# A change to a kernel

A Trainium2 kernel in raw Bass for eight cores. Each change is traced through the code before it is run; then its result is given, and at the end why.

## The inputs

From the reference program:

~~~python
D_MODEL = 1024
BATCH = 1
SEQ = 1024
DEPTH = 1
DEC_BATCH = 1
DEC_SEQ = 512
PAST_LEN = 128
GRID_W = 64
HEAD_DIM = 64
ATTN_HEADS = 8
ATTN_KV_HEADS = 2
ATTN_GROUP = ATTN_HEADS // ATTN_KV_HEADS
ATTN_WIDTH = ATTN_HEADS * HEAD_DIM
KV_WIDTH = ATTN_KV_HEADS * HEAD_DIM
Q_BLOCK = 128
ROPE_THETA = 10000.0
RWKV_HEADS = 8
RWKV_HEAD = 64
RWKV_WIDTH = RWKV_HEADS * RWKV_HEAD
DECAY_LORA = 64
AAA_LORA = 64
GATE_LORA = 128
N_DIR = 2
LNX_EPS = 64e-5
N_BRANCH = 2
D_FF = ((-(-8 * D_MODEL // 3) + 255) // 256) * 256
NORM_EPS = 1e-6
OFF_Q = 0
OFF_K = OFF_Q + ATTN_WIDTH
OFF_V = OFF_K + KV_WIDTH
OFF_R = OFF_V + KV_WIDTH
OFF_RK = OFF_R + RWKV_WIDTH
OFF_RV = OFF_RK + RWKV_WIDTH
OFF_WD = OFF_RV + RWKV_WIDTH
OFF_AD = OFF_WD + N_DIR * DECAY_LORA
OFF_GD = OFF_AD + N_DIR * AAA_LORA
OFF_GATE = OFF_GD + GATE_LORA
IN_COLS = OFF_GATE + N_BRANCH * D_MODEL
SHIFT_COLS = OFF_GATE - OFF_R
kernel_name = "hybrid_axial_gqa_rwkv7_bidir_encoder"
_drawn_inputs = setup_inputs
def setup_inputs(seed: int = 0) -> dict:
    key = jax.random.key(seed)
    ks = jax.random.split(key, 32)
    nrm = lambda k, shape, s: jax.random.normal(k, shape, jnp.float32) * s
    gain = lambda k, shape: 1.0 + 0.05 * jax.random.normal(k, shape, jnp.float32)
    L = DEPTH
    return {
        "x_prompt": nrm(ks[0], (BATCH, SEQ, D_MODEL), 1.0),
        "x_sample": nrm(ks[1], (DEC_BATCH, DEC_SEQ, D_MODEL), 1.0),
        "ln_mix_pre": gain(ks[2], (L, D_MODEL)),
        "ln_mix_post": gain(ks[3], (L, D_MODEL)),
        "ln_ffn_pre": gain(ks[4], (L, D_MODEL)),
        "ln_ffn_post": gain(ks[5], (L, D_MODEL)),
        "w_in": nrm(ks[6], (L, D_MODEL, IN_COLS), D_MODEL ** -0.5),
        "q_gain": gain(ks[7], (L, HEAD_DIM)),
        "k_gain": gain(ks[8], (L, HEAD_DIM)),
        "shift_mu": jax.random.uniform(ks[9], (L, SHIFT_COLS), jnp.float32),
        "w0": jax.random.uniform(ks[10], (L, N_DIR, RWKV_WIDTH), jnp.float32, -6.0, 0.0),
        "w_up": nrm(ks[11], (L, N_DIR, DECAY_LORA, RWKV_WIDTH), 0.5 * DECAY_LORA ** -0.5),
        "a0": nrm(ks[12], (L, N_DIR, RWKV_WIDTH), 0.2),
        "a_up": nrm(ks[13], (L, N_DIR, AAA_LORA, RWKV_WIDTH), 0.2 * AAA_LORA ** -0.5),
        "g_up": nrm(ks[14], (L, GATE_LORA, RWKV_WIDTH), GATE_LORA ** -0.5),
        "k_k": 0.85 + nrm(ks[15], (L, RWKV_WIDTH), 0.05),
        "k_a": gain(ks[16], (L, RWKV_WIDTH)),
        "r_k": nrm(ks[17], (L, RWKV_HEADS, RWKV_HEAD), 0.1),
        "lnx_w": gain(ks[18], (L, RWKV_WIDTH)),
        "lnx_b": nrm(ks[19], (L, RWKV_WIDTH), 0.01),
        "w_branch": nrm(ks[20], (L, N_BRANCH, ATTN_WIDTH, D_MODEL), ATTN_WIDTH ** -0.5),
        "w_out": nrm(ks[21], (L, D_MODEL, D_MODEL), D_MODEL ** -0.5),
        "w_ffn_in": nrm(ks[22], (L, D_MODEL, 2 * D_FF), D_MODEL ** -0.5),
        "w_ffn_out": nrm(ks[23], (L, D_FF, D_MODEL), D_FF ** -0.5),
    }
def setup_inputs(seed=0):
    import zlib
    import numpy as np
    out = dict(_drawn_inputs(seed))
    spreads = {}
    factors = {'q_gain': 8.0, 'k_gain': 8.0, 'w_up': 2.75, 'lnx_b': 26.205, 'k_k': 3.248, 'lnx_w': 3.169}
    for name, (base, spread) in spreads.items():
        noise = np.random.default_rng([zlib.crc32(name.encode()), seed]).standard_normal(out[name].shape)
        drawn = base * np.exp(spread * noise) if base else spread * noise
        out[name] = __import__('jax').numpy.asarray(drawn.astype(out[name].dtype))
    for name, factor in factors.items():
        out[name] = (out[name] * factor).astype(out[name].dtype)
    return out
~~~

## The kernel

This version passes the check below. Parts that the changes do not touch are left out, as marked.

~~~python
from contextlib import ExitStack
import numpy as np
import concourse.bass as bass
from concourse import mybir
F32 = mybir.dt.float32
F32R = mybir.dt.float32r
ALU = mybir.AluOpType
ACT = mybir.ActivationFunctionType
AX = mybir.AxisListType
P = 128
CORES = 8
D = 1024
KD = D // P
N_PROMPT, N_SAMPLE = 1024, 512
TB = 256
NB = N_PROMPT // TB
NPRE = NB - 1
PRE = NPRE * TB
N = PRE + TB
HALO = TB + 2
# ... lines 21 to 25 left out
GROUPS = 2
# ... lines 27 to 29 left out
PAIRS = KW
D_FF = 2816
KF = D_FF // P
EPS = 1e-6
# ... lines 34 to 41 left out
NB_IN = len(BLOCKS)
# ... lines 43 to 58 left out
class Steps:
    def __init__(self, sem, rounds):
        self.sem, self.at, self.ends, n = sem, {}, [], 0
        self.order = []
        for r, names in enumerate(rounds):
            for name in names:
                n += 1
                self.at[r, name] = n
# ... lines 67 to 69 left out
    def value(self, rnd, name):
        return self.at[rnd, name]
# ... lines 72 to 81 left out
class Scaled:
    def __init__(self, a, spare):
        self.spare = spare
        self.pre = spare[:, 0:PAIRS * 3 * PRE].rearrange("p (a c n) -> p a c n", a=PAIRS, c=3)
# ... lines 86 to 92 left out
class Constants:
    def __init__(self, a):
        self.par, self.sel = a.sb("par", [P, NPAR, PAIRS]), a.sb("sel", [P, NSEL])
        self.hs, self.id, self.ones = (a.sb(m, [P, P]) for m in ("hs", "id", "ones"))
# ... lines 97 to 99 left out
    def load(self, sp, at, const_in):
        for tile, name in ((self.hs, "headsum"), (self.id, "ident"), (self.par, "par"), (self.sel, "select")):
            sp.dma_start(tile[:], at[name]).then_inc(const_in, 16)
        for tile, name in zip(self.ln[1:], self.NORMS[1:]):
            sp.dma_start(tile[:], at[name]).then_inc(const_in, 16)
    NORMS = ("ln_mix_pre", "ln_mix_post", "ln_ffn_pre", "ln_ffn_post")
    LOADED = (4 + len(NORMS) - 1) * 16
class Preparation:
    def __init__(self, engines, sync_start, finished, PR, work):
        self.sync, self.pool, self.act, self.dve, self.pe = engines
        self.sync_start, self.finished, self.PR, self.work = sync_start, finished, PR, work
PIECES = 14
def preparation(a, sem, kind, const, scaled, at, uT, wd_s, ad_s, gd_s, lora_ready, stored, bonus_s=None, gt_s=None, lent=None):
# ... lines 113 to 115 left out
    W = 2 * TB if OWN else PRE
    par_s, rkh_s, ka1_s, sel_s, hs_s, id_s, ones_s = (
        const.par, const.rkh, const.ka1, const.sel, const.hs, const.id, const.ones)
# ... lines 119 to 122 left out
    work = tile("work", [P, 6 * W])
    kk_s, t_s, sig_s, al_s, cum_s, kd_s = (work[:, i * W:(i + 1) * W] for i in range(6))
    if OWN:
        sq_s, er_s = lent["sq"], a.sb("er", [P, W])
    else:
        sq_s = kd_s
# ... lines 129 to 136 left out
    units = lambda pre, own: [own if OWN else pre] * NU
    dve_prep = Steps(sem("dve_prep"), units(
        ["kkraw", "cum", "mid", "end", "clamp", "invert", "spread", "kk", "kfac", "centre", "before", "xa", "xb", "xk"],
        ["kkraw", "cum", "mid", "end", "clamp", "invert", "spread", "kk", "kfac", "centre", "before", "kb", "rb",
# ... lines 141 to 154 left out
    def load_up(sp, u):
        if u:
            sp.wait_ge(pe_prep.sem, pe_prep.value(u - 1, "xg" if OWN else "xa"))
        sp.dma_start(up_s[:, :, :], at["up_own" if OWN else "up_pre"][u]).then_inc(up_in, 16)
# ... lines 159 to 179 left out
    def act_piece(act, u, piece):
# ... lines 181 to 193 left out
                act.wait_ge(dve_prep.sem, dve_prep.value(u - 1, "before"))
# ... lines 195 to 203 left out
        if piece == 2:
            dve_did("kkraw")
            done(act.activation(sq_s[:, 0:one], kk_s[:, 0:one], ACT.Square), "square")
        if piece == 3:
            pe_did("sumsq")
            done(act.activation(nrm_s[:, 0:one // HD], PR[:, 0:one // HD], ACT.Sqrt), "norm")
            if OWN:
                pe_did("xg")
                done(act.activation(gt_s[:, p, :], PR[:, 2 * TB:3 * TB], ACT.Copy), "g")
        if piece == 6:
            pe_did("turnv")
            c0 = SLOTS_PRE if OWN else 0
            done(act.activation(scaled.vt[:, p, c0:c0 + one // P, :].rearrange("p a b -> p (a b)"),
                                PR[:, 0:one], ACT.Copy), "vt")
        if piece == 8:
            dve_did("before")
            if OWN:
                for name, tile, srcs in (("er", er_s, ((cum_s, -C), (sig_s, C))),
# ... lines 222 to 225 left out
                    for d, (src, scale) in enumerate(srcs):
                        t = slice(d * TB, (d + 1) * TB)
                        ins = act.activation(tile[:, t], src[:, t], ACT.Exp, scale=scale)
                    done(ins, name)
            else:
                done(act.activation(ea_s[:, :], sig_s[:, :], ACT.Exp, scale=-C), "ea")
                done(act.activation(eb_s[:, :], cum_s[:, :], ACT.Exp, scale=C), "eb")
            if OWN:
                for tile in (scaled.mid, scaled.end):
                    act.activation(tile[:, p, :, :], tile[:, p, :, :], ACT.Exp, scale=-C).then_inc(exps_done, 1)
            else:
                for tile in (mid_s, end_s):
                    act.activation(tile[:, p, :], tile[:, p, :], ACT.Exp, scale=-C).then_inc(exps_done, 1)
# ... lines 239 to 253 left out
    def dve_piece(dve, u, piece):
# ... lines 255 to 270 left out
        else:
            mid, end = mid_s[:, p, :], end_s[:, p, :]
            each = both = lambda tile: tile[:, :]
            out = lambda name: scaled.pre[:, p, "abk".index(name), :]
# ... lines 275 to 286 left out
        if piece == 3:
# ... lines 288 to 290 left out
            done(dve.tensor_tensor(end, chunks(cum_s)[:, :, P - 1], midc_s[:, 0:w // P], ALU.subtract), "end")
            dve.tensor_copy(mid, midc_s[:, 0:w // P])
        if piece == 4:
# ... lines 294 to 297 left out
            done(dve.reciprocal(nrm_s[:, 0:n], nrm_s[:, 0:n]), "invert")
            mine("invert")
# ... lines 300 to 309 left out
        if piece == 7:
            done(dve.tensor_tensor(chunks(cum_s), chunks(cum_s),
                                   midc_s[:, 0:w // P].unsqueeze(2).broadcast_to([P, w // P, P]), ALU.subtract),
                 "centre")
            mine("centre")
            done(dve.tensor_tensor(sig_s[:, 0:w], cum_s[:, 0:w], sig_s[:, 0:w], ALU.subtract), "before")
        if piece == 9 and OWN:
# ... lines 317 to 319 left out
            done(dve.tensor_tensor(sq_s[:, 0:TB], kd_s[:, 0:TB], kd_s[:, TB:2 * TB], ALU.add), "kb")
            mine("kb")
            dve.wait_ge(r_in, 16 * (u + 1))
            done(dve.scalar_tensor_tensor(out=sq_s[:, 0:TB], in0=r_s[:, :], scalar=rkh_s[:, p:p + 1],
                                          in1=sq_s[:, 0:TB], op0=ALU.mult, op1=ALU.mult), "rb")
# ... lines 325 to 344 left out
    def pe_piece(pe, u, piece):
# ... lines 346 to 366 left out
        if piece == 3:
            act_did("al")
            act_did("square")
            for c, t in enumerate(pieces):
                mm = pe.matmul(PR[:, 2 * c:2 * c + 2], sq_s[:, t], hs_s[:, 0:P:HD], start=True, stop=True)
# ... lines 372 to 385 left out
        if piece == 10 and OWN:
            pe.wait_ge(dve_prep.sem, dve_prep.value(u, "rb"))
            act_did("g")
            done(pe.matmul(PR[:, 2 * TB:3 * TB], hs_s[:, :], sq_s[:, 0:TB], start=True, stop=True), "sumrb")
# ... lines 390 to 392 left out
    return Preparation((sync_piece, pool_piece, act_piece, dve_piece, pe_piece), sync_start, finished, PR, work)
def project(nc, const, uT, scaled, wd_s, ad_s, k_att, br_s, gt_s, at):
    ctx = ExitStack()
    with ctx:
        a = Arena(nc, ctx, "pr")
        sem = lambda name: ctx.enter_context(nc.semaphore("pr_" + name))
        QK, QUARTERS = 2, KD // 2
        BANKS = 6
        h_hi, h_lo = (a.sb(n, [P, KD, NB, HALO], F32R) for n in ("h_hi", "h_lo"))
        rms = a.sb("rms", [P, NB, HALO])
        ln_s = const.ln[0]
        mu_s, mu1, muh = (a.sb(n, [P, NB_IN]) for n in ("mu", "mu1", "muh"))
        eps_s = a.sb("eps", [P, 1])
        w_s = [a.sb(f"w{i}", [P, KD * P]) for i in range(2)]
        w_hi = [a.sb(f"whi{i}", [P, KD, P], F32R) for i in range(2)]
        w_lo = [a.sb(f"wlo{i}", [P, KD, P], F32R) for i in range(2)]
        u_s = [a.sb(f"u{i}", [P, NB, HALO]) for i in range(2)]
        z_s = br_s[:, :, :].rearrange("p (i g) n -> p i g n", i=2)
        t_s = gt_s
        RING = 3
        sq_s = z_s[:, :, :, :].rearrange("p i g n -> p (i g n)")[:, 0:RING * QK * HALO].rearrange(
# ... lines 414 to 420 stand in the diff
        w_hi_ready, w_lo_ready = sem("w_hi_ready"), sem("w_lo_ready")
        product_done, u_scaled, neighbours, middles, mixed = (
            sem(m) for m in ("product_done", "u_scaled", "neighbours", "middles", "mixed"))
        tanh_done, z_stored = sem("tanh_done"), [sem(f"z_stored{i}") for i in range(2)]
        rstd_stored = sem("rstd_stored")
        first = lambda b: NPRE if b in OWN_BLOCKS else 0
        PRODUCTS = [(b, g) for b in range(NB_IN) for g in range(first(b), NB)]
        at_product = {bg: i for i, bg in enumerate(PRODUCTS)}
        products_to = lambda b: at_product[b, NB - 1] + 1
        split_view = lambda tile: tile[:, :].rearrange("p (k n) -> p k n", k=KD)
        z_of = lambda b: {B_WD: wd_s, B_AD: ad_s, B_K: k_att}.get(b)
        STORED = [b for b in range(NB_IN) if z_of(b) is None]
        def z_tile(b):
            tile = z_s[:, b % 2, :, :] if z_of(b) is None else z_of(b).rearrange("p (g n) -> p g n", g=NB)
            return tile[:, first(b):NB, :]
        def wait_stored(eng, b):
            eng.wait_ge(z_stored[b % 2], 16 * sum(i % 2 == b % 2 for i in STORED if i <= b))
        def wait_lora(pe):
            pe.wait_ge(const_in, const.LOADED)
            pe.wait_ge(tanh_done, 1)
# ... lines 441 to 447 stand in the diff
            for n, (b, g) in enumerate(PRODUCTS):
                begin(b, g)
                if n:
                    end(*PRODUCTS[n - 1])
                u, beside = divmod(n - START, BESIDE)
                for i in range(PIECES):
                    if 0 <= u < PAIRS and AFTER[i] == beside:
                        piece(u, i)
            end(*PRODUCTS[-1])
        def nothing(*_):
            pass
        with nc.Block() as block:
            @block.sync
            def _(sp):
                def load(b):
                    if b >= 2:
                        sp.wait_ge(w_lo_ready, b - 1)
                    sp.dma_start(w_s[b % 2][:, :], at["w_in"][b]).then_inc(w_loaded[b % 2], 16)
                def begin(b, g):
                    if g == first(b) and b + 2 < NB_IN:
                        load(b + 2)
                def end(b, g):
                    if b == 0 and g == NB - 1:
                        sp.wait_ge(rstds, NB)
                        sp.dma_start(const.rstd_own, rms[:, NB - 1, 1:TB + 1]).then_inc(rstd_stored, 16)
                    if g == NB - 1 and z_of(b) is None:
                        sp.wait_ge(mixed, b + 1)
                        place = uT[b][:, first(b) * TB:N]
# ... lines 476 to 492 stand in the diff
                walk(begin, end, lambda u, i: pre.sync(sp, u, i))
                for i in range(2):
                    wait_stored(sp, max(b for b in STORED if b % 2 == i))
                sp.wait_ge(rstd_stored, 16)
            @block.gpsimd
            def _(pool):
                def end(b, g):
                    if g == NB - 1:
                        u = u_s[b % 2][:, first(b):NB, :]
                        pool.wait_ge(u_scaled, products_to(b))
# ... lines 503 to 515 stand in the diff
                def split(b):
                    act.wait_ge(w_loaded[b % 2], 16 * (b // 2 + 1))
                    if b >= 2:
                        act.wait_ge(product_done, products_to(b - 2))
                    act.activation(w_hi[b % 2][:, :, :], split_view(w_s[b % 2]), ACT.Copy).then_inc(w_hi_ready, 1)
                def begin(b, g):
                    if g == first(b) and b + 1 < NB_IN:
                        split(b + 1)
                def end(b, g):
                    if g < NB - 1:
                        return
                    act.wait_ge(u_scaled, products_to(b))
                    if z_of(b) is None and any(i < b and i % 2 == b % 2 for i in STORED):
                        wait_stored(act, b - 2)
                    act.activation(z_tile(b), u_s[b % 2][:, first(b):NB, 1:TB + 1], ACT.Copy, scale=mu1[:, b:b + 1])\
                        .then_inc(middles, 1)
# ... lines 532 to 549 stand in the diff
                def split(b):
                    dve.wait_ge(w_hi_ready, b + 1)
                    if b >= 2:
                        dve.wait_ge(product_done, products_to(b - 2))
                    dve.tensor_tensor(w_lo[b % 2][:, :, :], split_view(w_s[b % 2]), w_hi[b % 2][:, :, :].bitcast(F32),
                                      ALU.subtract).then_inc(w_lo_ready, 1)
                def begin(b, g):
                    if g == first(b) and b + 1 < NB_IN:
                        split(b + 1)
                def end(b, g):
                    n = at_product[b, g]
                    dve.wait_ge(product_done, n + 1)
                    if b >= 2 and g == first(b):
                        dve.wait_ge(mixed, b - 1)
                        dve.wait_ge(middles, b - 1)
                    if b == 0:
                        dve.wait_ge(rstds, g + 1)
                    dve.tensor_tensor(u_s[b % 2][:, g, :], u_ps[n % BANKS][:, 0:HALO], rms[:, g, :], ALU.mult)\
                        .then_inc(u_scaled, 1)
                    if g == NB - 1:
                        dve.wait_ge(middles, b + 1)
                        dve.wait_ge(neighbours, b + 1)
# ... lines 572 to 592 stand in the diff
                dve.wait_ge(par_ready, 1)
                walk(begin, end, lambda u, i: pre.dve(dve, u, i))
            @block.tensor
            def _(pe):
                def sum_squares(g):
                    for n in range(g * QUARTERS, (g + 1) * QUARTERS):
                        pe.wait_ge(squares, n + 1)
                        if g >= 2:
                            pe.wait_ge(stds, g - 1)
                        for k in range(QK):
                            mm = pe.matmul(pre.PR[:, g % 2 * 512:g % 2 * 512 + HALO], const.ones[:, :], sq_s[:, n % RING, k, :],
                                           start=n % QUARTERS == 0 and k == 0, stop=n % QUARTERS == QUARTERS - 1 and k == QK - 1)
                        mm.then_inc(sums, 1)
                def begin(b, g):
                    n = at_product[b, g]
                    if b == 0:
                        sum_squares(g)
                        pe.wait_ge(h_lo_ready, KD * (g + 1))
                    if g == first(b):
# ... lines 612 to 614 left out
                    product(pe, u_ps[n % BANKS][:, 0:HALO],
                            (lambda k: w_hi[b % 2][:, k, :], lambda k: w_lo[b % 2][:, k, :]),
                            (lambda k: h_hi[:, k, g, :], lambda k: h_lo[:, k, g, :]), KD).then_inc(product_done, 1)
                pe.wait_ge(ones_in, 16)
                walk(begin, nothing, lambda u, i: pre.pe(pe, u, i))
def attend_and_prepare(nc, const, first_tiles, banks, begin, scaled, br_s, gt_s, wd_s, ad_s, k_att, uT, at):
    ctx = ExitStack()
    with ctx:
        a = Arena(nc, ctx, "at")
        sem = lambda name: ctx.enter_context(nc.semaphore("at_" + name))
# ... lines 625 to 639 left out
        after = 3 * TB + P
        mx = [first_tiles.small[:, after + i * NI:after + (i + 1) * NI].rearrange("p (t g) -> p t g", g=NG) for i in U2]
        rms_s = [a.sb(f"rms{u}", [P, NT, 2]) for u in U2]
        g_s, swap_s, eps_s = a.sb("g", [P, GROUPS]), first_tiles.small[:, 3 * TB:3 * TB + P], a.sb("eps", [P, 1])
# ... lines 644 to 651 left out
        own = preparation(Arena(nc, ctx, "po"), lambda name: ctx.enter_context(nc.semaphore("po_" + name)), "own",
                          const, scaled, at, uT, wd_s, ad_s, gd_s, wait_lora, lambda sp, b: None, br_s[:, KW:2 * KW, :], gt_s,
                          first_tiles.lent(banks))
        hs_s, id_s = const.hs, const.id
        q_in = sem("q_in")
        eps_set, squares, sums, roots, spread, norms, turned, normed = (
            sem(m) for m in ("eps_set", "squares", "sums", "roots", "spread", "norms", "turned", "normed"))
# ... lines 659 to 680 left out
        def walk(prep, attend, start):
            work = [(u, piece) for u in range(PAIRS) for piece in range(PIECES)]
            done = 0
            for i, step in enumerate(ATTEND):
                attend(*step)
                while done < len(work) and done < (i - NORMED) * len(work) / (PREPARED - NORMED):
                    prep(*work[done])
# ... lines 688 to 696 left out
        with nc.Block() as block:
            @block.sync
            def _(sp):
                sp.dma_start(qk_s[1], uT[B_Q[0]]).then_inc(q_in, 16)
                for tile, src in ((g_s, at["gains"]), (swap_s, at["swap"])):
                    sp.dma_start(tile[:, :], src).then_inc(turn_in, 16)
                for u in U2:
                    for tile, src in ((cos_s, at["cos"]), (sin_s, at["sin"])):
                        sp.dma_start(tile[u], src[u]).then_inc(tables_in[u], 16)
# ... lines 706 to 708 left out
                for tile, rows in ((qu_s, "q_rows"), (ku_s, "k_rows")):
                    sp.dma_start(tile[HD:P, :], at[rows]).then_inc(rows_in, 16)
# ... lines 711 to 714 left out
            def _(pool):
                for u in U2:
                    pool.dma_start(va[u][:, :, HD:P], at["valid"].rearrange("p (t n) -> p t n", t=NT)).then_inc(va_set, 16)
# ... lines 718 to 724 left out
            def _(act):
                act.wait_ge(eps_set, 1)
                def attend(what, u, *i):
                    if what == "norm":
                        if u:
                            act.wait_ge(q_in, 16)
                        act.activation(o_s[u], qk_s[u], ACT.Square).then_inc(squares, 1)
                        act.wait_ge(sums, u + 1)
                        act.activation(rms_s[u][:, :, :].rearrange("p t h -> p (t h)"), first[:, u * TG:u * TG + NT * 2],
                                       ACT.Sqrt, scale=1.0 / HD, bias=eps_s[:, :]).then_inc(roots, 1)
# ... lines 735 to 737 left out
                    if what == "heads":
                        for m, (tile, hi, ps) in enumerate(((ku_s, k_hi, second), (qu_s, q_hi, third))):
                            act.wait_ge(headed, u * 2 + m + 1)
                            act.activation((tile if u else hi)[0:HD, :], ps[0:HD, :], ACT.Copy).then_inc(kept if u else hi_ready, 1)
                    if what == "parts":
                        act.wait_ge(shifted, u * NI)
                        act.wait_ge(kept, 2)
                        for tile, hi in ((ku_s, k_hi), (qu_s, q_hi)):
                            act.activation(hi[0:HD, :], tile[0:HD, :], ACT.Copy).then_inc(hi_ready, 1)
                    if what == "shift":
                        kt = i[0]
                        for g in range(NG):
# ... lines 750 to 752 left out
                            act.activation(e_s[:, kt, g * TG:(g + 1) * TG], bank(second, g), ACT.Exp, scale=SCALE)\
# ... lines 754 to 756 left out
            def _(dve):
                dve.memset(eps_s[:, :], EPS).then_inc(eps_set, 1)
                def attend(what, u, *i):
                    if what == "norm":
                        dve.wait_ge(roots, u + 1)
                        dve.reciprocal(rms_s[u][:, :, :], rms_s[u][:, :, :]).then_inc(norms, 1)
# ... lines 763 to 766 left out
                    if what == "turn" and u == 0:
                        dve.wait_ge(turn_in, 32)
                        dve.wait_ge(rows_in, 32)
                        for tile, rows, scale in ((q_hi, qu_s, 1.0), (k_hi, ku_s, 1.0), (q_lo, qu_s, 0.0), (k_lo, ku_s, 0.0)):
                            ins = dve.tensor_scalar(tile[HD:P, :], rows[HD:P, :], scale, None, ALU.mult)
# ... lines 772 to 781 left out
                    if what == "heads" and u == 0:
                        for m, (ps, hi, lo) in enumerate(((second, k_hi, k_lo), (third, q_hi, q_lo))):
                            dve.wait_ge(hi_ready, m + 1)
                            dve.tensor_tensor(lo[0:HD, :], ps[0:HD, :], hi[0:HD, :].bitcast(F32), ALU.subtract).then_inc(lo_ready, 1)
# ... lines 786 to 791 left out
                    if what == "parts":
                        for m, (x, hi, lo) in enumerate(((ku_s, k_hi, k_lo), (qu_s, q_hi, q_lo))):
                            dve.wait_ge(hi_ready, u * 2 + m + 1)
                            dve.tensor_tensor(lo[0:HD, :], x[0:HD, :], hi[0:HD, :].bitcast(F32), ALU.subtract)\
# ... lines 796 to 808 left out
                    if what == "normal":
# ... lines 810 to 814 left out
                        dve.reciprocal(rec, bank(third, g)[HD:P, :]).then_inc(norm_step, 1)
# ... lines 816 to 824 left out
            def _(pe):
                def attend(what, u, *i):
                    if what == "norm":
                        pe.wait_ge(squares, u + 1)
# ... lines 829 to 831 left out
                        mm.then_inc(sums, 1)
# ... lines 833 to 841 left out
                    if what == "heads":
# ... lines 843 to 846 left out
                        for m, (ps, heads) in enumerate(((second, [(half(u), t, t) for t in parts]), (third, of_q))):
# ... lines 848 to 851 left out
                            for rows, src, dst in heads:
                                pe.matmul(ps[0:HD, dst], id_s[:, rows], cos_s[m][:, src], start=True, stop=False)
                                mm = pe.matmul(ps[0:HD, dst], swap_s[:, rows], sin_s[m][:, src], start=False, stop=True)
# ... lines 855 to 906 left out
BLOCK = 16
NBLK = P // BLOCK
# ... lines 909 to 913 left out
class First:
    def __init__(self, a):
# ... lines 916 to 919 left out
        self.qu, self.ku, self.vals, self.small, self.sq_up, self.work = (
# ... lines 921 to 924 left out
    def lent(self, banks):
        tiles = {m: self.small[:, i * TB:(i + 1) * TB] for i, m in enumerate("kvr")}
        tiles["sq"], tiles["up"] = self.sq_up[:, 0:TB], self.sq_up[:, TB:TB + NUP_OWN * P].rearrange("p (a n) -> p a n", n=P)
        return dict(tiles, work=self.work, PR=banks)
# ... lines 929 to 936 left out
def recurrence(nc, ctx, const, y_s, S_own, ring, scaled, first, banks, blocks_a, blocks_z, fetch_end, at):
    sem = lambda name: ctx.enter_context(nc.semaphore("rw_" + name))
    D2 = R2 = range(2)
    PP = PAIRS // 2
    ROUNDS = [("pre", pp, s) for pp in range(PP) for s in range(SLOTS_PRE)]
# ... lines 942 to 957 left out
    hs_s, id_s = const.hs, const.id
# ... lines 959 to 971 left out
    def x(r, d, name, q=slice(0, P)):
# ... lines 973 to 976 left out
        return scaled.pre[q, pair_of(r, d), "abk".index(name), cols]
    TABLES = 16 * 2
    tables_in, masks_in, zeroed, entered, fetched = (
        sem(m) for m in ("tables_in", "masks_in", "zeroed", "entered", "fetched"))
    rounds = lambda pre, own_: [own_ if own(r) else pre for r in range(NR)]
# ... lines 982 to 1042 left out
    def place(m, d, rr, h):
        at = ((2 * d + rr) * 2 + h) * NBLK
        return slice(at, at + NBLK)
# ... lines 1046 to 1061 left out
    def send_solution(sp, m, part):
        if part == len(STEPS) - 1:
# ... lines 1064 to 1075 left out
            for rr in range(2):
                for d in D2:
                    src = blocks_z[m, d, rr].rearrange("h b (j i) -> (b j) h i", i=BLOCK)
                    sp.dma_start(Zc_s[rr][:, 2 * d:2 * d + 2, :], src).then_inc(z_in, 16)
# ... lines 1080 to 1158 left out
    def load_masks(sp):
        for tile, src in ((causal_s, at["causal"].rearrange("d a p n -> p d a n")), (same_s, at["same_block"]), (eye_s, at["eye"])):
            sp.dma_start(tile[:], src).then_inc(masks_in, 16)
# ... lines 1162 to 1165 left out
    def run():
        with ExitStack() as stage:
# ... lines 1168 to 1172 left out
            T = [[a.sb(f"T{i}{d}", [P, 2 * P]) for d in D2] for i in R2]
# ... lines 1174 to 1178 left out
            with nc.Block() as block:
                @block.sync
                def _(sp):
                    for d in D2:
                        sp.dma_start(level_s[:, d, :, :], at["levels"][d].rearrange("l p n -> p l n")).then_inc(tables_in, 16)
                    def scan(r, n):
                        if r == FETCH_AT and n == 0:
                            sp.wait_ge(pe_scan.sem, pe_scan.whole(PP * SLOTS_PRE))
                            fetch_end(sp, fetched)
                            sp.dma_start(spare_parts(scaled.spare)[3][1], const.rstd_own).then_inc(fetched, 16)
# ... lines 1189 to 1204 left out
                def _(act):
                    def turn(r, what):
                        if what == "bk":
# ... lines 1208 to 1210 left out
                            act_turn.done(act.activation(bk_s[r % SZ][:, :, :, :].rearrange("p a b n -> p (a b n)"),
                                                         FR[1][:, :], ACT.Copy), r, "bk")
                        if what == "X":
# ... lines 1214 to 1216 left out
                            act_turn.done(act.activation(X[r % SZ][:, :, :].rearrange("p a n -> p (a n)"), FR[0][:, :],
                                                         ACT.Copy), r, "X")
                    def level(m, n, part):
                        if part == "Z":
                            for i in R2:
                                for d in D2:
                                    act.wait_ge(pe_level.sem, pe_level.value(m, f"Z{n}_{i}{d}"))
                                    act_level.done(act.activation(Z[(2 * m + i) % SZ][:, d, :], INV[i][d][:, 0:2 * P], ACT.Copy),
                                                   m, f"Z{n}_{i}{d}")
                    def scan(r, n):
                        for d in D2:
                            if n == 0:
                                act.wait_ge(pe_scan.sem, pe_scan.value(r, f"p_{d}"))
                                act_scan.done(act.activation(p_s[d][:, :], SN[d][:, 0:P], ACT.Copy), r, f"p_{d}")
                            if n == 1:
                                act.wait_ge(pe_scan.sem, pe_scan.value(r, f"u_{d}"))
                                act_scan.done(act.activation(u_s[d][:, :], SN[d][:, P:2 * P], ACT.Copy), r, f"u_{d}")
                            if n == 4 and goes_on(r):
                                p, s = pair_of(r, d), step_of(r)
                                act.wait_ge(pe_scan.sem, pe_scan.value(r, f"ys_{d}"))
                                for h in range(2):
                                    q = half(h)
                                    scale = scaled.between[q, p, d:d + 1] if own(r) else scaled.keep[q, p, s:s + 1]
                                    ins = act.activation(S(r, d)[q, q], SN[d][q, q], ACT.Copy, scale=scale)
# ... lines 1241 to 1416 left out
FETCHED = 4
def spare_parts(spare):
    x, sq = (spare[:, i * KD * TB:(i + 1) * KD * TB].rearrange("p (k n) -> p k n", k=KD) for i in range(2))
    at = 2 * KD * TB
    w = [spare[:, at + i * KD * P:at + (i + 1) * KD * P] for i in range(FETCHED)]
    at += FETCHED * KD * P
    return x, sq, w, [spare[:, at + i * TB:at + (i + 1) * TB] for i in range(4)]
def fetch(sp, spare, at, fetched):
    x, _, w, (_, rstd, *_) = spare_parts(spare)
    sp.dma_start(x, at["xT_own"]).then_inc(fetched, 16)
    for j, tile in enumerate(w):
        sp.dma_start(tile, at["w_rest"][j]).then_inc(fetched, 16)
def finish(nc, yT, br_s, y_s, gt_s, spare, weights, const):
    ctx = ExitStack()
    with ctx:
        a = Arena(nc, ctx, "fi")
        sem = lambda name: ctx.enter_context(nc.semaphore("fi_" + name))
        RING = FETCHED
# ... lines 1435 to 1437 left out
        T = TB
# ... lines 1439 to 1448 left out
        x_s, sq_s, w_s, (std, rstd, *s_s) = spare_parts(spare)
        m_s = a.sb("m", [P, KD, T])
        ln_s = const.ln
        ones_s, eps_s = const.ones, a.sb("eps", [P, 1])
        h_hi, h_lo = (a.sb(m, [P, KD, T], F32R) for m in ("h_hi", "h_lo"))
# ... lines 1454 to 1456 left out
        w_hi = [a.sb(f"whi{i}", [P, KD, P], F32R) for i in range(RING)]
        w_lo = [a.sb(f"wlo{i}", [P, KD, P], F32R) for i in range(RING)]
# ... lines 1459 to 1463 left out
        par_s, id_s, lnx_eps = const.par, const.id, a.sb("lnx_eps", [P, 1])
# ... lines 1465 to 1471 left out
        eps_set = sem("eps_set")
        squares, gathered, halved, sums, stds, rstds = (
            sem(n) for n in ("squares", "gathered", "halved", "sums", "stds", "rstds"))
        h_hi_ready, h_lo_ready = sem("h_hi_ready"), sem("h_lo_ready")
# ... lines 1476 to 1478 left out
        w_loaded = [sem(f"w_loaded{i}") for i in range(RING)]
# ... lines 1480 to 1491 left out
        QUARTERS = 4
        of = lambda q: slice(q * KD // QUARTERS, (q + 1) * KD // QUARTERS)
        with nc.Block() as block:
            @block.sync
            def _(sp):
                for j in range(RING, JOBS):
                    kt = kind_of(j)[3]
                    sp.wait_ge(w_lo_ready, j - RING + 1)
                    sp.dma_start(w_s[j % RING][:, 0:kt * P], weights[j][:, 0:kt * P]).then_inc(w_loaded[j % RING], 16)
                for q in range(QUARTERS):
                    k = (q + 1) * KD // QUARTERS
# ... lines 1503 to 1505 left out
                    sp.dma_start(yT[:, of(q), :], x_s[:, of(q), :]).then_inc(y_stored, 16)
                sp.wait_ge(y_stored, 16 * QUARTERS)
            @block.gpsimd
            def _(pool):
                for n in range(2):
                    for k in range(POOL_ADDS if n else KD):
                        pool.wait_ge(scaled, KD * n + k + 1)
                        pool.tensor_tensor(x_s[:, k, :], x_s[:, k, :], m_s[:, k, :], ALU.add).then_inc(added, 1)
            @block.scalar
            def _(act):
                def split_high(j):
                    kt = kind_of(j)[3]
                    if j >= RING:
                        act.wait_ge(w_loaded[j % RING], 16 * (j // RING))
                        act.wait_ge(product_done, j - RING + 1)
                    act.activation(w_hi[j % RING][:, 0:kt, :], view(w_s[j % RING], kt), ACT.Copy).then_inc(w_hi_ready, 1)
                def root(n):
                    act.wait_ge(sums, n + 1)
                    act.activation(std[:, :], SUM, ACT.Sqrt, scale=1.0 / D, bias=eps_s[:, :]).then_inc(stds, 1)
                def high_parts(ln):
                    for k in range(KD):
                        act.activation(h_hi[:, k, :], x_s[:, k, :], ACT.Copy, scale=ln[:, k:k + 1]).then_inc(h_hi_ready, 1)
                act.wait_ge(eps_set, 1)
                split_high(0)
                high_parts(ln_s[0])
# ... lines 1531 to 1533 left out
                act.activation(ysq_s, y_s[:, :, :].rearrange("p c n -> p (c n)"), ACT.Square).then_inc(y_squares, 1)
                for j in range(JOBS):
# ... lines 1536 to 1538 left out
                    if j == J_FFN:
                        split_high(j + AHEAD + 1)
                        root(X2)
                    if j == 0:
                        act.wait_ge(stat, 4)
                        act.activation(var[:, :], var[:, :], ACT.Sqrt, scale=1.0 / HD, bias=lnx_eps[:, :]).then_inc(y_stds, 1)
                    if j == J_BRANCH - 3:
                        act.wait_ge(br_ready, 1)
                        act.activation(br_hi[:, :, :], br_s[:, :, :], ACT.Copy).then_inc(br_hi_ready, 1)
# ... lines 1548 to 1550 left out
                    if kind == "branch":
                        act.wait_ge(merged, k + 1)
                        act.activation(g_hi[:, k, :], p_s[k % 2][:, :], ACT.Copy).then_inc(g_hi_ready, 1)
# ... lines 1554 to 1556 left out
                    if kind == "ffn_in" and i == 1:
                        act.wait_ge(inner, k + 1)
                        act.activation(f_hi[:, k, :], p_s[k % 2][:, :], ACT.Copy).then_inc(f_hi_ready, 1)
                    if kind == "out" or kind == "ffn_out" and i == 2:
                        act.wait_ge(product_done, j + 1)
                        act.activation(sq_s[:, k, :], out_ps(k), ACT.Square).then_inc(squares, 1)
                    if j == J_FFN - 1:
                        root(OUT)
                        for k in range(KD):
                            act.wait_ge(added, k + 1)
                            act.activation(h_hi[:, k, :], x_s[:, k, :], ACT.Copy, scale=ln_s[2][:, k:k + 1]).then_inc(h_hi_ready, 1)
                        act.activation(sq_s[:, :, :], x_s[:, :, :], ACT.Square).then_inc(squares, 1)
                    if j == JOBS - 1:
                        root(FFN)
            @block.vector
            def _(dve):
                dve.memset(lnx_eps[:, :], LNX_EPS)
                dve.memset(eps_s[:, :], EPS).then_inc(eps_set, 1)
                y = y_s[:, :, :].rearrange("p c (h n) -> p (c h) n", n=HD)
                over = lambda s: s[:, :].unsqueeze(2).broadcast_to([P, H2, HD])
                def centre_y():
# ... lines 1578 to 1581 left out
                    dve.tensor_tensor(y, y, over(mean), ALU.subtract).then_inc(stat, 1)
# ... lines 1583 to 1586 left out
                def norm_y():
                    dve.wait_ge(y_stds, 1)
                    dve.reciprocal(var[:, :], var[:, :]).then_inc(stat, 1)
# ... lines 1590 to 1601 left out
                def low(j):
                    if j < JOBS:
                        kt = kind_of(j)[3]
                        dve.wait_ge(w_hi_ready, j + 1)
                        dve.tensor_tensor(w_lo[j % RING][:, 0:kt, :], view(w_s[j % RING], kt),
                                          w_hi[j % RING][:, 0:kt, :].bitcast(F32), ALU.subtract).then_inc(w_lo_ready, 1)
                def invert(n):
                    dve.wait_ge(stds, n + 1)
                    dve.reciprocal(rstd[:, :], std[:, :]).then_inc(rstds, 1)
                    dve.wait_ge(rstds, n + 1)
                def low_part(n, ln, k):
                    dve.wait_ge(h_hi_ready, KD * n + k + 1)
                    dve.scalar_tensor_tensor(out=h_lo[:, k, :], in0=x_s[:, k, :], scalar=ln[:, k:k + 1],
                                             in1=h_hi[:, k, :].bitcast(F32), op0=ALU.mult, op1=ALU.subtract)\
                        .then_inc(h_lo_ready, 1)
                def gather(n, k):
                    dve.wait_ge(squares, n * (KD + 1) + k + 1)
                    if k:
                        if k > 1:
                            dve.wait_ge(gathered, n * KD + k - 1)
                        dve.tensor_tensor(sq_s[:, 0, :], sq_s[:, 0, :], sq_s[:, k, :], ALU.add).then_inc(gathered, 1)
                def gather_x2():
                    dve.wait_ge(squares, KD + 1)
                    for i, half in enumerate((KD // 2, KD // 4, KD // 8)):
                        if i:
                            dve.wait_ge(halved, i)
                        ins = dve.tensor_tensor(sq_s[:, 0:half, :], sq_s[:, 0:half, :], sq_s[:, half:2 * half, :], ALU.add)
                        ins.then_inc(halved if half > 1 else gathered, 1)
                def merged_low(k):
                    dve.wait_ge(g_hi_ready, k + 1)
                    dve.tensor_tensor(g_lo[:, k, :], p_s[k % 2][:, :], g_hi[:, k, :].bitcast(F32), ALU.subtract)\
                        .then_inc(g_lo_ready, 1)
                def inner_low(k):
                    dve.wait_ge(f_hi_ready, k + 1)
                    dve.tensor_tensor(f_lo[:, k, :], p_s[k % 2][:, :], f_hi[:, k, :].bitcast(F32), ALU.subtract)\
                        .then_inc(f_lo_ready, 1)
                def scale(n, k):
                    dve.scalar_tensor_tensor(out=m_s[:, k, :], in0=out_ps(k), scalar=ln_s[2 * n + 1][:, k:k + 1], in1=rstd[:, :],
                                             op0=ALU.mult, op1=ALU.mult).then_inc(scaled, 1)
                low(0)
                for k in range(KD):
                    low_part(0, ln_s[0], k)
                low(1)
                centre_y()
                for j in range(JOBS):
# ... lines 1647 to 1658 left out
                    if j == J_BRANCH - 3:
                        dve.wait_ge(br_hi_ready, 1)
                        dve.tensor_tensor(br_lo[:, :, :], br_s[:, :, :], br_hi[:, :, :].bitcast(F32), ALU.subtract)\
# ... lines 1662 to 1676 left out
                    if kind == "ffn_in":
                        if j == J_FFN:
                            gather_x2()
                            low(j + AHEAD)
                            invert(X2)
# ... lines 1682 to 1698 left out
                    if j == J_FFN - 1:
                        invert(OUT)
                        LEAD = 4
                        for k in range(KD + LEAD):
                            if k < KD:
                                scale(0, k)
                            if k >= LEAD:
                                low_part(1, ln_s[2], k - LEAD)
                    if j == JOBS - 1:
# ... lines 1708 to 1710 left out
                        for k in range(POOL_ADDS, KD):
                            dve.wait_ge(scaled, KD + k + 1)
                            dve.tensor_tensor(x_s[:, k, :], x_s[:, k, :], m_s[:, k, :], ALU.add).then_inc(added_late, 1)
            @block.tensor
            def _(pe):
                def sum_squares(n):
                    pe.wait_ge(gathered, (KD - 1, KD, 2 * KD - 1)[n])
                    if n:
                        pe.wait_ge(stds, n)
                    pe.matmul(SUM, ones_s[:, :], sq_s[:, 0, :], start=True, stop=True).then_inc(sums, 1)
                for j in range(JOBS):
# ... lines 1722 to 1747 left out
                    elif kind == "out":
                        if k < 4:
                            pe.wait_ge(gated, k + 3)
                        else:
                            pe.wait_ge(squares, k - 3)
# ... lines 1753 to 1763 left out
                    else:
# ... lines 1765 to 1767 left out
                        if i == 0 and k >= 4:
                            pe.wait_ge(squares, KD + 1 + k - 3)
# ... lines 1770 to 1797 left out
        before = [(b, False) for b in range(self.block)]
        after = [(b, True) for b in range(n_blocks - 1, self.block, -1)]
# ... lines 1800 to 1862 left out
def layout(inputs):
    f = {n: np.asarray(v)[0] for n, v in inputs.items()}
    shared = dict(shape_constants())
    split = NB_IN * P
# ... lines 1867 to 1870 left out
    mu = np.concatenate([np.zeros(6 * P, np.float32), f["shift_mu"]])
# ... lines 1872 to 1902 left out
def build(nc, shapes):
    at = {n: nc.dram_tensor(n, shape, F32, kind="ExternalInput").ap() for n, shape in shapes.items()}
# ... lines 1905 to 1908 left out
    blocks_z = nc.dram_tensor("blocks_z", [rounds // 2, 2, 2, 2, NBLK, BLOCK * BLOCK], F32, kind="Internal").ap()
    with nc.sbuf_tensor("branches", [P, 2 * KW, TB], F32) as br_s, nc.sbuf_tensor("rw_gate", [P, KW, TB], F32) as gt_s, \
            nc.sbuf_tensor("y", [P, CB, WIDTH], F32) as y_s, nc.sbuf_tensor("spare", [P, PAIRS * 3 * PRE], F32) as spare, \
            ExitStack() as always:
        const = Constants(Arena(nc, always, "co"))
# ... lines 1914 to 1938 left out
~~~

## The check

Each version is built for the chip and then run in the instruction-level simulator with its race detector on. The run must end, and the outputs must be finite and agree with the reference within bounds. A version can fail by a data race, a semaphore race, a deadlock, NaN or inf, wrong values, a read of memory that it has not written, or a refusal by the build. The simulator fills memory that was never written with NaN and refuses most reads of bytes that still belong to an earlier tile.

## Change 1, to the kernel above

~~~diff
--- before.py
+++ after.py
@@ -414,7 +414,7 @@
             "p (r k n) -> p r k n", r=RING, k=QK)
         u_ps = [a.ps(f"u_ps{i}") for i in range(BANKS)]
         ones_in, const_in, par_ready = sem("ones_in"), sem("const_in"), sem("par_ready")
-        par_in, x_in = sem("par_in"), [sem(f"x_in{i}") for i in range(QUARTERS)]
+        ln_in, mu_in, eps_set, x_in = sem("ln_in"), sem("mu_in"), sem("eps_set"), [sem(f"x_in{i}") for i in range(QUARTERS)]
         squares, sums, stds, rstds = sem("squares"), sem("sums"), sem("stds"), sem("rstds")
         h_hi_ready, h_lo_ready, mu_ready = sem("h_hi_ready"), sem("h_lo_ready"), sem("mu_ready")
         w_loaded = [sem(f"w_loaded{i}") for i in range(2)]
@@ -441,7 +441,7 @@
             pe.wait_ge(mixed, B_AD + 1)
         pre = preparation(Arena(nc, ctx, "pp"), lambda name: ctx.enter_context(nc.semaphore("pp_" + name)), "pre",
                           const, scaled, at, uT, wd_s, ad_s, None, wait_lora, wait_stored)
-        x_s = pre.work[:, 0:KD * HALO].rearrange("p (i k n) -> p i k n", i=QUARTERS, k=QK)
+        x_s = pre.work[:, 0:2 * KD * HALO].rearrange("p (j i k n) -> p j i k n", j=2, i=QUARTERS, k=QK)
         START, BESIDE = products_to(B_RV[0]) + NB, 9
         AFTER = (0, 2, 2, 4, 5, 6, 7, 7, 8, 8, 8, 8, 8, 8)
         def walk(begin, end, piece):
@@ -476,17 +476,18 @@
                         if b in B_Q:
                             place = uT[B_Q[0]][:, B_Q.index(b) * TB:(B_Q.index(b) + 1) * TB]
                         sp.dma_start(place, z_tile(b)).then_inc(z_stored[b % 2], 16)
-                sp.dma_start(const.ones[:, :], at["ones"]).then_inc(ones_in, 16)
-                for tile, src in ((ln_s, at["ln_mix_pre"]), (mu_s, at["mu"])):
-                    sp.dma_start(tile[:, :], src).then_inc(par_in, 16)
+                sp.dma_start(ln_s[:, :], at["ln_mix_pre"]).then_inc(ln_in, 16)
                 for g in range(NB):
                     for i in range(QUARTERS):
-                        if g:
-                            sp.wait_ge(h_lo_ready, KD * (g - 1) + QK * (i + 1))
-                            sp.wait_ge(squares, QUARTERS * (g - 1) + i + 1)
-                        sp.dma_start(x_s[:, i, :, :], at["xT"][g][:, i * QK:(i + 1) * QK, :]).then_inc(x_in[i], 16)
+                        if g >= 2:
+                            sp.wait_ge(h_lo_ready, KD * (g - 2) + QK * (i + 1))
+                            sp.wait_ge(squares, QUARTERS * (g - 2) + i + 1)
+                        sp.dma_start(x_s[:, g % 2, i, :, :], at["xT"][g][:, i * QK:(i + 1) * QK, :]).then_inc(x_in[i], 16)
                     if g == 0:
+                        sp.dma_start(const.ones[:, :], at["ones"]).then_inc(ones_in, 16)
                         load(0)
+                    if g == 1:
+                        sp.dma_start(mu_s[:, :], at["mu"]).then_inc(mu_in, 16)
                         const.load(sp, at, const_in)
                         pre.sync_start(sp)
                 load(1)
@@ -503,13 +504,6 @@
                         if b:
                             pool.wait_ge(mixed, b)
                         pool.tensor_tensor(t_s[:, first(b):NB, :], u[:, :, 0:TB], u[:, :, 2:HALO], ALU.add).then_inc(neighbours, 1)
-                for g in range(NB):
-                    for i in range(QUARTERS):
-                        n = g * QUARTERS + i
-                        pool.wait_ge(x_in[i], 16 * (g + 1))
-                        if n >= RING:
-                            pool.wait_ge(sums, n - RING + 1)
-                        pool.tensor_tensor(sq_s[:, n % RING, :, :], x_s[:, i, :, :], x_s[:, i, :, :], ALU.mult).then_inc(squares, 1)
                 walk(nothing, end, lambda u, i: pre.pool(pool, u, i))
             @block.scalar
             def _(act):
@@ -532,18 +526,28 @@
                     if b == B_WD:
                         act.wait_ge(mixed, b + 1)
                         act.activation(wd_s, wd_s, ACT.Tanh).then_inc(tanh_done, 1)
-                act.wait_ge(mu_ready, 1)
-                for g in range(NB):
-                    for i in range(QUARTERS):
-                        act.wait_ge(x_in[i], 16 * (g + 1))
-                        for k in range(i * QK, (i + 1) * QK):
-                            act.activation(h_hi[:, k, g, :], x_s[:, i, k % QK, :], ACT.Copy, scale=ln_s[:, k:k + 1])\
-                                .then_inc(h_hi_ready, 1)
-                        if g == 0 and i == QUARTERS - 1:
-                            split(0)
+                def root(g):
                     act.wait_ge(sums, QUARTERS * (g + 1))
                     act.activation(rms[:, g, :], pre.PR[:, g % 2 * 512:g % 2 * 512 + HALO], ACT.Sqrt, scale=1.0 / D,
                                    bias=eps_s[:, :]).then_inc(stds, 1)
+                act.wait_ge(ln_in, 16)
+                act.wait_ge(eps_set, 1)
+                for g in range(NB):
+                    for i in range(QUARTERS):
+                        n = g * QUARTERS + i
+                        act.wait_ge(x_in[i], 16 * (g + 1))
+                        for k in range(i * QK, (i + 1) * QK):
+                            act.activation(h_hi[:, k, g, :], x_s[:, g % 2, i, k % QK, :], ACT.Copy, scale=ln_s[:, k:k + 1])\
+                                .then_inc(h_hi_ready, 1)
+                        if n >= RING:
+                            act.wait_ge(sums, n - RING + 1)
+                        act.activation(sq_s[:, n % RING, :, :], x_s[:, g % 2, i, :, :], ACT.Square).then_inc(squares, 1)
+                        if g == 0 and i == QUARTERS - 1:
+                            split(0)
+                        if g and i == 1:
+                            root(g - 1)
+                root(NB - 1)
+                act.wait_ge(mu_ready, 1)
                 walk(begin, end, lambda u, i: pre.act(act, u, i))
             @block.vector
             def _(dve):
@@ -572,21 +576,26 @@
                         z = z_tile(b)
                         dve.scalar_tensor_tensor(out=z, in0=t_s[:, first(b):NB, :], scalar=muh[:, b:b + 1], in1=z,
                                                  op0=ALU.mult, op1=ALU.add).then_inc(mixed, 1)
-                dve.memset(eps_s[:, :], EPS)
-                dve.wait_ge(par_in, 32)
+                dve.memset(eps_s[:, :], EPS).then_inc(eps_set, 1)
+                def invert(g):
+                    dve.wait_ge(stds, g + 1)
+                    dve.reciprocal(rms[:, g, :], rms[:, g, :]).then_inc(rstds, 1)
+                dve.wait_ge(ln_in, 16)
+                for g in range(NB):
+                    for k in range(KD):
+                        dve.wait_ge(h_hi_ready, KD * g + k + 1)
+                        dve.scalar_tensor_tensor(out=h_lo[:, k, g, :], in0=x_s[:, g % 2, k // QK, k % QK, :], scalar=ln_s[:, k:k + 1],
+                                                 in1=h_hi[:, k, g, :].bitcast(F32), op0=ALU.mult, op1=ALU.subtract)\
+                            .then_inc(h_lo_ready, 1)
+                        if g and k == KD - 3:
+                            invert(g - 1)
+                    if g == 0:
+                        split(0)
+                invert(NB - 1)
+                dve.wait_ge(mu_in, 16)
                 dve.tensor_scalar(mu1[:, :], mu_s[:, :], -1.0, 1.0, ALU.mult, ALU.add)
                 dve.tensor_scalar(muh[:, :], mu_s[:, :], 0.5, None, ALU.mult).then_inc(mu_ready, 1)
                 dve.wait_ge(mu_ready, 1)
-                for g in range(NB):
-                    for k in range(KD):
-                        dve.wait_ge(h_hi_ready, KD * g + k + 1)
-                        dve.scalar_tensor_tensor(out=h_lo[:, k, g, :], in0=x_s[:, k // QK, k % QK, :], scalar=ln_s[:, k:k + 1],
-                                                 in1=h_hi[:, k, g, :].bitcast(F32), op0=ALU.mult, op1=ALU.subtract)\
-                            .then_inc(h_lo_ready, 1)
-                    if g == 0:
-                        split(0)
-                    dve.wait_ge(stds, g + 1)
-                    dve.reciprocal(rms[:, g, :], rms[:, g, :]).then_inc(rstds, 1)
                 dve.wait_ge(const_in, const.LOADED)
                 dve.tensor_scalar(const.rkh[:, :], const.par[:, R_K, :], 0.5, None, ALU.mult)
                 dve.tensor_scalar(const.ka1[:, :], const.par[:, K_A, :], -1.0, 1.0, ALU.mult, ALU.add).then_inc(par_ready, 1)
~~~

### Trace

1. The hunks in order.
 - Semaphores: `par_in` becomes `ln_in`, `mu_in` and `eps_set`. `x_in` stays a list of QUARTERS = 4.
 - `x_s` becomes two slots (`j=2`) over `pre.work`, columns 0 to 2·KD·HALO.
 - Sync: the `ones` load moves after g = 0's x loads, and mu, `const.load` and `pre.sync_start` move to g = 1. The x loads wait only from g = 2 and write slot `g % 2`.
 - Pool: the squares loop is removed.
 - ACT: it takes the squares into `sq_s`, `root(g)` is deferred into the next g, and the waits on `ln_in` and `eps_set` come first, with `mu_ready` last.
 - DVE: the memset increments `eps_set`, the `h_lo` loop moves ahead of the mu arithmetic, and `invert(g-1)` runs at k = 5 of the next g.

2. Size of `x_s`. 2·8·258 = 4128 columns. For kind "pre", W = PRE = 3·256 = 768, and `work` is `[P, 6 * W]` = 4608 columns. The view fits, and no tile grows. Slot 0 is 0..2064 and slot 1 is 2064..4128, so the view now also lies over `al_s`, `cum_s` and part of `kd_s`.

3. Can the preparation write those columns while x is still read? The printed writers are ACT and DVE pieces inside `walk`. DVE enters its walk after `invert(NB - 1)`, which waits for `stds` 4. ACT issues root(3) behind `sums` 16, PE makes `sums` 16 after `squares` 16, and DVE's own `h_lo` waits cover all 32 `h_hi_ready`. Every ACT reader of x is therefore behind that point; DVE's own `h_lo` reads come before its `mu_ready` increment, for which both DVE and ACT wait before their walks. The body of `pre.sync_start` is left out, so what it loads is not seen; the printed `load_up` writes `up_s`, which is not `work`.

4. Slot reuse. At g = 2, i = 0, sync waits `h_lo_ready` ≥ 8·0 + 2 and `squares` ≥ 1. DVE makes `h_lo` k = 0, 1 of g = 0 after the matching `h_hi`, and ACT's first square is n = 0. All three readers of quarter 0 in slot 0 are done. At g = 3, i = 3 the values are 8 + 8 = 16 and 4 + 4 = 8, which finish quarter 3 of g = 1. The bytes are not overwritten early.

5. Does each wait on `x_in[i]` name one load? Sync issues, for g = 0 and i = 0..3, `sp.dma_start(x_s[:, g % 2, i, :, :], ...).then_inc(x_in[i], 16)`. Then `ones`, `load(0)`, and for g = 1 the same four semaphores again. Line `if g >= 2:` guards nothing at g = 1, and `load(0)` has no wait because `if b >= 2` is false. Two x loads can be in flight on `x_in[0]`: g = 0 into slot 0 and g = 1 into slot 1.

6. ACT's first wait is `act.wait_ge(x_in[i], 16 * (g + 1))` = 16 on `x_in[0]`. By the Trainium skill's DMA page, a DMA's 16 comes from up to 16 engines finishing independently, completion is not FIFO per issuing engine, and two DMAs in flight on one semaphore let the earlier threshold pass with the later DMA's increments. So 16 can be, for instance, ten increments of g = 0 and six of g = 1, with part of slot 0 not yet landed. The two sharing one sync queue does not order their completions.

7. Does some other wait separate them? Before the change, g = 1 waited on `h_lo_ready` ≥ 2(i+1) and `squares` ≥ i + 1, both of which follow the consumption of g = 0, so only one load per `x_in[i]` was outstanding. That wait now belongs to g − 2. At g = 2 the waits prove g = 0 consumed but not g = 1 landed, so the wait for 32 can likewise be met by increments of g = 1 mixed with g = 2; at g = 3 the same holds for 48 against 64. There are four semaphores by quarter, not eight by quarter and slot. Nothing printed closes this.

8. The other loads: `w_loaded[b % 2]` is gated by `w_lo_ready`, and `ln_in`, `mu_in` and `ones_in` have one DMA each. `const_in` is waited at the full `LOADED`. These hold.

9. Could the new order hang? In ACT at g = 1, n = 4 needs `sums` 2 and n = 5 needs 3, both from PE's `sum_squares(0)`, fed by the four squares of g = 0 (n = 3 waits `sums` 1). root(0) needs 4. n = 7 needs `sums` 5, from `sum_squares(1)`, behind product (0,0), which needs `h_lo_ready` 8 and block 0's split; DVE's `split(0)` follows `w_hi_ready` 1 from ACT after g = 0. At g = 2, PE waits `stds` 1, made at g = 1. DVE's `invert(g-1)` at k = 5 needs root(g−1), which ACT issues before `h_hi` k = 4. root(3) needs `sums` 16, from `sum_squares(3)`, after `stds` 2 and product (0,2). The cycle does not close.

10. `sq_s` ring: ACT writes n only after `sums` n − 2, that is, after the matmuls of n − 3. PSUM: root(g) reads `PR` columns from `g % 2 * 512`, a whole 2 KiB bank each, while PE may write the other; `stds` g − 1 guards return to the same bank. No bank conflict shows.

11. New operands and moved reads. ACT Square on SBUF fp32 is legal. `eps_s` is read after `eps_set`, `ln_s` after `ln_in`, `mu1` by ACT after `mu_ready`, and DVE's mu arithmetic after `mu_in`. `sq_s` overlies `z_s`, first written in the walk behind all sums. These accesses are ordered.

12. Weighing: arithmetic, lifetime, space and deadlock all come out clean. One fault stands, and it is met at the first x wait: 16 on `x_in[0]` can be met by increments of either of two unordered loads, and the later g values repeat it. The numbers may well come out right in the simulator's timing, but a detector that checks which increments can satisfy a wait should report it. The forecast is a semaphore race on `x_in`; the data race on slot 0 is its consequence and ranks second.

Verdict before the run: it fails with a semaphore race (chance of passing: 10 in 100).

### Result

The version failed with a semaphore race.

~~~text
SemaphoreRace: Activation (I-297) waits for semaphore $106 pr_x_in0 >= 16, which can be met by SP (I-53) (incremented it to 16) and also by SP (I-59) (incremented it to 32): on hardware the wait may pass after either.
~~~

## Trying a fix

Steps 5 to 7 found this fault: Activation's I-297 waits for pr_x_in0 >= 16, while SP's I-53 (to 16) and I-59 (to 32) are the slot 0 and slot 1 loads. A separate semaphore per slot and quarter keeps both loads in flight without mixed counts.

~~~diff
--- before.py
+++ after.py
@@ -415,5 +415,6 @@
         u_ps = [a.ps(f"u_ps{i}") for i in range(BANKS)]
         ones_in, const_in, par_ready = sem("ones_in"), sem("const_in"), sem("par_ready")
-        ln_in, mu_in, eps_set, x_in = sem("ln_in"), sem("mu_in"), sem("eps_set"), [sem(f"x_in{i}") for i in range(QUARTERS)]
+        ln_in, mu_in, eps_set = sem("ln_in"), sem("mu_in"), sem("eps_set")
+        x_in = [[sem(f"x_in{j}_{i}") for i in range(QUARTERS)] for j in range(2)]
         squares, sums, stds, rstds = sem("squares"), sem("sums"), sem("stds"), sem("rstds")
         h_hi_ready, h_lo_ready, mu_ready = sem("h_hi_ready"), sem("h_lo_ready"), sem("mu_ready")
@@ -483,5 +484,5 @@
                             sp.wait_ge(h_lo_ready, KD * (g - 2) + QK * (i + 1))
                             sp.wait_ge(squares, QUARTERS * (g - 2) + i + 1)
-                        sp.dma_start(x_s[:, g % 2, i, :, :], at["xT"][g][:, i * QK:(i + 1) * QK, :]).then_inc(x_in[i], 16)
+                        sp.dma_start(x_s[:, g % 2, i, :, :], at["xT"][g][:, i * QK:(i + 1) * QK, :]).then_inc(x_in[g % 2][i], 16)
                     if g == 0:
                         sp.dma_start(const.ones[:, :], at["ones"]).then_inc(ones_in, 16)
@@ -536,5 +537,5 @@
                     for i in range(QUARTERS):
                         n = g * QUARTERS + i
-                        act.wait_ge(x_in[i], 16 * (g + 1))
+                        act.wait_ge(x_in[g % 2][i], 16 * (g // 2 + 1))
                         for k in range(i * QK, (i + 1) * QK):
                             act.activation(h_hi[:, k, g, :], x_s[:, g % 2, i, k % QK, :], ACT.Copy, scale=ln_s[:, k:k + 1])\
~~~

Each semaphore now has one load outstanding. ACT waits for 16, 16, 32, 32 at g = 0 to 3; the second load on each semaphore follows the readers of its slot through h_lo_ready and squares, hence also the first wait. Four more semaphores are needed, and left-out lines could contain a use of x_in or exhaust the supply. A fault in the reordered startup could also surface, but the printed dependencies close, so passing is likely. Chance of passing: 88 in 100.

The patched version passed the check.

The run confirms that the patched version ends with values within bounds and without a reported race; it was not run on a chip. The patch cures the fault. It adds no wait and gives up neither the second slot nor the g = 1 load issued ahead; its price is four more semaphores. The three edits depend on one another and were tested together. The printed lines show no other place to mend.

## Why change 1 failed

The Trainium skill's DMA page states the deciding rule: up to 16 engines add to the count independently, so with two DMAs in flight on one semaphore the later one can fill the earlier threshold. It asks for one semaphore per in-flight slot. Before the change, the waits under `if g:` held each x load until the previous load of that quarter had landed and been read.

A run on a chip could come out wrong: ACT may read slot 0 partly stale, as that page reports observing on trn2 in a test program. For this kernel: not run.

The trace in hindsight. The forecast of a semaphore race was right. Steps 5 and 6 decided it, and step 7 rightly located the lost protection. One wording in step 6 is off: the wait on `x_in[0]` is ACT's first wait on a load of x, but ACT waits for `ln_in` and `eps_set` before it, as step 1 says. The counts of step 9 stand: the line `act.wait_ge(sums, n - RING + 1)` with RING = 3 gives 2 for n = 4, 3 for n = 5 and 5 for n = 7. The patched version kept the order of ACT, DVE and PE and passed, which settles the hang question of step 9 and the ring question of step 10 under the simulator. Step 3 left `pre.sync_start` unseen; its body is still not shown, but the pass reports no race from it.

To carry over. When a buffer that DMAs fill goes from one slot to two and its reuse wait moves from g − 1 to g − 2, check for each wait whether a load that it does not count can add to its semaphore before the counted loads have landed. Several loads may share a semaphore when the wait counts them all, as with `const_in`; otherwise order the later load after the wait or after the counted increments, or give each slot its own semaphore and recount the thresholds.
